# A change to a kernel

A Trainium2 kernel in raw Bass. Each change is traced through the code before it is run; then its result is given, and at the end why.

## The inputs

From the reference program:

~~~python
D_MODEL = 2048
BATCH = 1
SEQ = 256
DEPTH = 1
D_RNN = 2048
RNN_BLOCKS = 16
RNN_BLOCK_W = D_RNN // RNN_BLOCKS
CONV_W = 4
LRU_C = 8.0
HEAD_DIM = 128
HEADS_PER_GROUP = 8
DILATED_GROUPS = ((128, 1), (512, 4), (2048, 16))
N_GROUPS = len(DILATED_GROUPS)
N_ATTN_HEADS = N_GROUPS * HEADS_PER_GROUP
D_QKV = N_ATTN_HEADS * HEAD_DIM
D_ATTN_OUT = HEADS_PER_GROUP * HEAD_DIM
ATTN_BLOCK = 128
ROPE_THETA = 500000.0
ROT_DIM = HEAD_DIM // 4
NORM_EPS = 1e-6
SPLIT_SIZES = (D_RNN, D_RNN, D_QKV, D_QKV, D_QKV, D_ATTN_OUT, D_MODEL, D_MODEL)
D_IN_TOTAL = 2 * D_RNN + 3 * D_QKV + D_ATTN_OUT + 2 * D_MODEL
DEPTH_2 = 2
CTX_LEN = 256
GRID_W = 64
D_MIX = D_MODEL
ATT_WIDTH = D_MIX // 2
POOL_WIDTH = D_MIX // 4
CONV_WIDTH = D_MIX - ATT_WIDTH - POOL_WIDTH
ATT_HEADS = 8
ATT_HD = ATT_WIDTH // (2 * ATT_HEADS)
ATT_VD = 2 * ATT_HD
POOL_WINDOWS = (2, 4, 8, 16)
POOL_GROUPS = len(POOL_WINDOWS)
POOL_GD = POOL_WIDTH // POOL_GROUPS
CONV_K = 31
Q_BLOCK = 128
EPS = 1e-6
def setup_inputs(seed=0):
    out = dict(first_inputs(seed))
    for name, value in second_inputs(seed + 1).items():
        if name != "x":
            out[name + "_2"] = value
    return out
def setup_inputs(seed=0):
    import zlib
    import numpy as np
    out = dict(_drawn_inputs(seed))
    spreads = {}
    factors = {'b_rg': 8.0,
     'b_ig': 8.0,
     'ln_post_g': 3.881,
     'b_mod_2': 4.352,
     'norm_g_2': 5.092,
     'lambda_q1_2': 6.335,
     'lambda_k1_2': 6.06,
     'lambda_q2_2': 7.448,
     'lambda_k2_2': 64.0,
     'subln_g_2': 23.649,
     'pool_scale_2': 8.0,
     'b_dw_2': 34.087,
     'conv_ln_g_2': 32.185,
     'conv_ln_b_2': 64.0}
    for name, (base, spread) in spreads.items():
        noise = np.random.default_rng([zlib.crc32(name.encode()), seed]).standard_normal(out[name].shape)
        drawn = base * np.exp(spread * noise) if base else spread * noise
        out[name] = jnp.asarray(drawn.astype(out[name].dtype))
    for name, factor in factors.items():
        out[name] = (out[name] * factor).astype(out[name].dtype)
    return out
~~~

## The kernel

This version passes the check below. Parts that the changes do not touch are left out, as marked.

~~~python
from contextlib import ExitStack
import math
import concourse.bass as bass
from concourse import mybir
F32 = mybir.dt.float32
F32R = mybir.dt.float32r
ALU = mybir.AluOpType
ACT = mybir.ActivationFunctionType
AX = mybir.AxisListType
ds = bass.ds
P = 128
T = 256
NT = T // P
D = 2048
KT = D // P
CH = 512
EPS = 1e-6
D_RNN = 2048
HG = 8
# ... lines 20 to 24 left out
AG_COL = V_COL + D_QKV
GR_COL = AG_COL + HG * P
GA_COL = GR_COL + D
TAPS1 = 4
SCALE1 = float(P) ** -0.5
LK, SK = 4, 2
NLOAD, NSPLIT = 4, 4
IT1 = 4
# ... lines 33 to 40 stand in the diff
HP = H2 // 2
POOL_W = D // 4
GD = POOL_W // 4
TAPS2 = 31
HALO = TAPS2 // 2
PADW = 16
# ... lines 47 to 54 left out
        self.sem, self.base, self.n = sem, 0, 0
    def link(self, ins):
        ins.then_inc(self.sem, 1)
        self.n += 1
        return self.base + self.n
# ... lines 60 to 68 left out
def build_program(nc, t, out):
    with ExitStack() as ctx:
        KB = 1024
        base = nc.sbuf_base + (-nc.sbuf_base) % 64
        def at(name, off, shape, dt=F32):
            return nc.alloc_sbuf_tensor_at(name, shape, dt, offset=base + off)
        def sem(name):
            return ctx.enter_context(nc.semaphore(name))
        raw = at("raw", 0, [P, NLOAD, LK, CH])
        w_hi = at("w_hi", 32 * KB, [P, NSPLIT, SK, CH], F32R)
        w_lo = at("w_lo", 48 * KB, [P, NSPLIT, SK, CH], F32R)
# ... lines 80 to 82 left out
        cols_b = at("cols_b", c0 + 1024, [P, P])
# ... lines 84 to 90 left out
        h_hi = at("h_hi", regH, [P, KT, T], F32R)
        h_lo = at("h_lo", regH + 16 * KB, [P, KT, T], F32R)
        u_hi = at("u_hi", regU, [P, KT, T], F32R)
        u_lo = at("u_lo", regU + 16 * KB, [P, KT, T], F32R)
        o_hi = at("o_hi", regO, [P, HG, T], F32R)
        o_lo = at("o_lo", regO + 8 * KB, [P, HG, T], F32R)
        rt = 152 * KB
# ... lines 98 to 110 left out
        sg = at("sg", o3, [P, 4, T])
# ... lines 112 to 119 left out
        m_hi = at("m_hi", rt, [P, KT, T], F32R)
        m_lo = at("m_lo", rt + 16 * KB, [P, KT, T], F32R)
        sig = at("sig", rt + 32 * KB, [P, NT, CH])
        mm = at("mm", rt + 36 * KB, [P, NT, CH])
        mt = at("mt", rt + 40 * KB, [P, NT, CH])
# ... lines 125 to 127 left out
        y_tc = at("y_tc", regU, [P, NT, D])
        x_res = at("x_res", regU + 16 * KB, [P, NT, D])
        g_bc = at("g_bc", regO, [P, D])
        rows_a = at("rows_a", rt + 24 * KB, [P, P])
        rows_b = at("rows_b", rt + 24 * KB + 512, [P, P])
# ... lines 133 to 150 stand in the diff
        stg = at("stg", rt, [P, NT, CH])
        stg2 = at("stg2", rt + 4 * KB, [P, NT, CH])
# ... lines 153 to 178 left out
        gbc = at("gbc", rt + 8 * KB, [P, D])
        ytmp = at("ytmp", rt, [P, NT, CH])
# ... lines 181 to 187 stand in the diff
        LAM, NRM, CV, CCV, BDW, PSC = 0, 16, 48, 64, 80, 88
        raw_ready = [sem(f"raw_ready{i}") for i in range(NLOAD)]
        hi_ready, lo_ready, split_used = (sem(n) for n in ("hi_ready", "lo_ready", "split_used"))
        const_in, x_in, rows_in = sem("const_in"), sem("x_in"), sem("rows_in")
        colsT, cols_ready, sp_ready, spn_ready = sem("colsT"), sem("cols_ready"), sem("sp_ready"), sem("spn_ready")
# ... lines 193 to 196 left out
        roped, qkT_ps, qkT_sb, scores_ps, masked, negmax, probs = (
            sem(n) for n in ("roped", "qkT_ps", "qkT_sb", "scores_ps", "masked", "negmax", "probs"))
        pT_ps, pT_sb, pv_ps, og_ready, oT_ps, oT_hi, oT_lo = (
            sem(n) for n in ("pT_ps", "pT_sb", "pv_ps", "og_ready", "oT_ps", "oT_hi", "oT_lo"))
# ... lines 201 to 203 left out
        gate_read, branch_read, merged, mT_ps, m_hi_r, m_lo_r = (
            sem(n) for n in ("gate_read", "branch_read", "merged", "mT_ps", "m_hi_r", "m_lo_r"))
        y_dve, y_act, out_done = sem("y_dve"), sem("y_act"), sem("out_done")
# ... lines 207 to 212 left out
            def at(self, name, value):
                use = self.use - (name == "roped")
                return self.sems[name], self.totals[name] * use + value
# ... lines 216 to 223 stand in the diff
            xr_in=32, ev_act=STRAIGHT + 2 * HP, ev_dve=STRAIGHT + 2 * HP,
# ... lines 225 to 230 left out
        STREAMS = [("c0", 0, 1, False, True), ("x0", 0, 0, True, True), ("c1", 1, 1, False, False), ("x1", 1, 0, True, True)]
        whole = uses("s", WHOLE, 3)
        ST = [whole[0], whole[1], uses("ctx", dict(xr_in=32, ev_act=4, ev_dve=4, kT_ps=2, kT_sb=4), 1)[0], whole[2]]
        w1 = t["w_in"][0]
        def ktiles(w, lg, cols):
            return w[lg * LK * P:(lg + 1) * LK * P, cols].rearrange("(k p) n -> p k n", p=P)
        def load(sp, lg0, n, first_use, pieces):
            slot = n % NLOAD
            if not first_use:
# ... lines 240 to 250 stand in the diff
            return pieces
        class Turns:
            def __init__(self, start, turn, per):
                assert start % 8 == 0 and per % 8 == 0
                self.sg = start + turn * per
                self.lg = start // 2 + turn * (per // 2)
                self.uses = start // 8 + turn * (per // 8)
        def hi(act, q, n, fresh=False):
            slot = (n // 2) % NLOAD
            if n % 2 == 0:
                act.wait_ge(raw_ready[slot], 32 * (q.uses + n // 8 + 1))
            if not fresh:
                act.wait_ge(split_used, q.sg + (n - NSPLIT + 1))
            act.activation(w_hi[:, n % NSPLIT], raw[:, slot, (n % 2) * SK:(n % 2) * SK + SK],
                           ACT.Copy).then_inc(hi_ready, 1)
        def lo(dve, q, n):
            slot = (n // 2) % NLOAD
            dve.wait_ge(hi_ready, q.sg + (n + 1))
            dve.tensor_tensor(w_lo[:, n % NSPLIT], raw[:, slot, (n % 2) * SK:(n % 2) * SK + SK],
                              w_hi[:, n % NSPLIT].bitcast(F32), ALU.subtract).then_inc(lo_ready, 1)
        def products(pe, q, n, pair, k0, a_hi, a_lo, start, stop):
            pe.wait_ge(lo_ready, q.sg + (n + 1))
            s = n % NSPLIT
            for k in range(SK):
                for m in range(NT):
                    tok = slice(m * P, (m + 1) * P)
                    b, e = start and k == 0, stop and k == SK - 1
                    pe.matmul(acc[pair][m][:, :], a_hi[:, k0 + k, tok], w_hi[:, s, k], start=b, stop=False)
                    pe.matmul(acc[pair][m][:, :], a_hi[:, k0 + k, tok], w_lo[:, s, k], start=False, stop=False)
                    last = pe.matmul(acc[pair][m][:, :], a_lo[:, k0 + k, tok], w_hi[:, s, k], start=False, stop=e)
            last.then_inc(split_used, 1)
        Q1 = lambda turn: Turns(0, turn, SG1)
# ... lines 283 to 299 stand in the diff
        lam_init = [0.8 - 0.6 * math.exp(-0.3 * l) for l in range(LAYERS)]
        block = ctx.enter_context(nc.Block())
        @block.sync
        def _(sp):
# ... lines 304 to 325 left out
            def iteration(it, first):
# ... lines 327 to 332 left out
                for c in range(CH1):
                    for g in range(4):
                        if c in ranges:
                            cols = [ds(b + 256 * it, 256) for b in ranges[c]]
                            pieces = two_ranges(w1, g, cols)
                        else:
                            pieces = halves(w1, g, ds((0 if c == 0 else D_RNN) + CH * it, CH))
                        load(sp, q.lg, 4 * c + g, first and c == 0, pieces)
                    if c == 0:
                        gate_weights(it, first)
# ... lines 343 to 366 stand in the diff
                if not whole:
                    for c in range(4):
                        for g in range(4):
                            load(sp, QA(s).lg, 4 * c + g, False, halves(w, g, slice(K2 + CH * c, K2 + CH * (c + 1))))
                    return
                for c, col in enumerate((AC, BC, UP, GP, GC)):
                    for g in range(4):
                        load(sp, QA(s).lg, 4 * c + g, False, halves(w, g, slice(col, col + CH)))
                with sp.Fori(0, HP) as p:
                    for c, cols in enumerate(((0, K2), (V2, G2))):
                        for g in range(4):
                            load(sp, QP(s, p).lg, 4 * c + g, False, two_ranges(w, g, [ds(b + 256 * p, 256) for b in cols]))
                with sp.Fori(0, NCH // 2) as i2:
# ... lines 380 to 402 stand in the diff
                    pool.wait_ge(y_act, NCH)
                else:
                    pool.wait_ge(*ST[1].at("res", 2 * NCH * NT))
                    pool.wait_ge(*ST[1].at("sink", 32))
                    pool.wait_ge(*ST[1].at("conv", 4))
                pool.dma_start(rows_c[0:TAPS2 * 4, :], t["w_dw_2"][l].rearrange("j (k p) -> (j k) p", p=P)).then_inc(M["wdw_in"], 16)
                for i, name in enumerate(("lambda_q1_2", "lambda_k1_2", "lambda_q2_2", "lambda_k2_2")):
# ... lines 410 to 425 stand in the diff
                    pool.wait_ge(y_dve, NCH + NT)
                    for m in range(NT):
                        pool.dma_start(x_mid[m * P:(m + 1) * P, :], x_res[:, m]).then_inc(x1_out, 16)
                    src = t["ctx_2"][0]
                elif s == 1:
                    pool.wait_ge(x1_out, 32)
                    src = x_mid
                elif s == 2:
                    src = c_mid
# ... lines 435 to 451 left out
                def link(ins):
                    nonlocal n
                    ins.then_inc(S["win"], 1)
                    n += 1
                    pool.wait_ge(*S.at("win", n))
# ... lines 457 to 477 left out
            def ends(s):
# ... lines 479 to 483 left out
                pool.dma_start(lng[:, :], t["conv_ln_g_2"][l:l + 1].to_broadcast([P, CH])).then_inc(S["fin_in"], 16)
                pool.dma_start(lnb[:, :], t["conv_ln_b_2"][l:l + 1].to_broadcast([P, CH])).then_inc(S["fin_in"], 16)
                pool.wait_ge(*S.at("yc_lo", 1))
                src = t["ctx_2"][0] if s == 0 else x_mid
# ... lines 488 to 495 stand in the diff
                    dst = out
                else:
                    pool.wait_ge(*S.at("res", 2 * NCH * NT))
                    dst = c_mid if s == 0 else x_mid
# ... lines 500 to 506 stand in the diff
            ends(0)
            source(1)
# ... lines 509 to 515 stand in the diff
# ... lines 516 to 518 left out
        def _(pe):
# ... lines 520 to 675 left out
            pe.wait_ge(u_lo_r, IT1)
            def t_merged(n):
                pe.wait_ge(merged, 2 * n + 2)
                for j in range(4):
                    for m in range(NT):
# ... lines 681 to 745 stand in the diff
# ... lines 746 to 757 left out
            def stream(s):
# ... lines 759 to 914 left out
                with pe.Fori(0, NCH // 2) as i2:
                    q = QO(s, i2)
                    for half in range(2):
                        if half == 0:
                            pe.wait_ge(*S.at("res", 2 * NT * (2 * i2)))
                        else:
# ... lines 921 to 934 stand in the diff
# ... lines 935 to 938 left out
        def _(act):
# ... lines 940 to 1066 left out
            softmax_exp(last_it)
# ... lines 1068 to 1094 stand in the diff
                act.activation(xr[:, m], y_tc[:, m], ACT.Square, accum_out=small[:, m:m + 1]).then_inc(ss_ready, 1)
            act.wait_ge(ms_ready, 2)
# ... lines 1097 to 1114 stand in the diff
                S = ST[s]
# ... lines 1116 to 1134 left out
            def stream(s):
# ... lines 1136 to 1269 left out
                act.activation(u_hi[:, 12:16, :], ycv[:, :, :], ACT.Copy).then_inc(S["yc_hi"], 1)
                with act.Fori(0, NCH // 2) as i2:
                    for n in range(16):
                        hi(act, QO(s, i2), n)
# ... lines 1274 to 1289 stand in the diff
            stream(3)
            act.wait_ge(*ST[3].at("res", 2 * NCH * NT))
# ... lines 1292 to 1296 left out
        def _(dve):
# ... lines 1298 to 1332 left out
            def seq(ins):
                step.link(ins)
                step.wait(dve)
# ... lines 1336 to 1505 left out
            row_max(last_it)
# ... lines 1507 to 1542 stand in the diff
                step.link(dve.scalar_tensor_tensor(out=y_tc[:, m], in0=y_tc[:, m], scalar=small[:, 6 + m:7 + m],
                                                   in1=g_bc[:, :], op0=ALU.mult, op1=ALU.mult))
            step.wait(dve)
            for m in range(NT):
# ... lines 1547 to 1572 stand in the diff
                dve.tensor_reduce(sm[:, 0:2], lamv[:, 0:4:2], AX.X, ALU.add).then_inc(M["lam_p"], 1)
                dve.wait_ge(*M.at("lam_e", 1))
                seq(dve.tensor_tensor(sm[:, 4:5], sm[:, 3:4], sm[:, 2:3], ALU.subtract))
                seq(dve.tensor_scalar(sm[:, 4:5], sm[:, 4:5], lam_init[l], None, ALU.subtract))
# ... lines 1577 to 1585 stand in the diff
                for n in range(32):
                    lo(dve, q, n)
                    if n in (11, 19):
                        c = n // 8 - 1
                        dve.wait_ge(split_used, STR_SG[s] + 8 * (c + 1))
# ... lines 1591 to 1598 left out
            def stream(s):
# ... lines 1600 to 1651 left out
                    dve.tensor_tensor(u_lo[:, k, :], pair_of(X[2]), u_hi[:, k, :].bitcast(F32), ALU.subtract).then_inc(S["o_lo"], 1)
# ... lines 1653 to 1805 left out
                def residual(n, half):
# ... lines 1807 to 1809 left out
                        dve.tensor_tensor(ytmp[:, m], acc[half][m][:, :], gbc[:, c], ALU.mult).then_inc(S["res"], 1)
                    dve.wait_ge(*S.at("res", 2 * NT * n + NT))
                    for m in range(NT):
                        dve.tensor_tensor(xo[:, m, c], xo[:, m, c], ytmp[:, m], ALU.add).then_inc(S["res"], 1)
                with dve.Fori(0, NCH // 2) as i2:
                    for n in range(16):
                        lo(dve, QO(s, i2), n)
# ... lines 1817 to 1828 stand in the diff
            stream(3)
# ... lines 1830 to 1835 left out
def constants():
# ... lines 1837 to 1854 left out
    tok = np.arange(T)
    ang2 = np.stack([(p.astype(np.float32)[:, None] * inv2[None, :]).astype(np.float32) for p in (tok // 64, tok % 64)], 1)
    axial = np.stack([np.cos(ang2), np.sin(ang2)]).astype(np.float32)
    axial = np.ascontiguousarray(axial.reshape(2, NT, P, 32).transpose(2, 0, 1, 3))
    select = np.array([[1, 0], [0, 1], [1, 0], [0, 1], [1, 1]], np.float32)
    half = np.array([1, 2, 4, 8])[:, None]
    count = np.minimum(tok[None, :] + half, T) - np.maximum(tok[None, :] - half, 0)
    recip = (np.float32(1.0) / count.astype(np.float32)).astype(np.float32)[None]
    return {"axial_table": axial, "mod_select": select, "window_reciprocals": recip, "identity": np.eye(P, dtype=np.float32), "rope_table": rope, "dilated_masks": masks}
# ... lines 1864 to 1881 left out
~~~

## The check

Each version is built for the chip and then run in the instruction-level simulator with its race detector on. The run must end, and the outputs must be finite and agree with the reference within bounds. A version can fail by a data race, a semaphore race, a deadlock, NaN or inf, wrong values, a read of memory that it has not written, or a refusal by the build. The simulator fills memory that was never written with NaN and refuses most reads of bytes that still belong to an earlier tile.

## Change 1, to the kernel above

~~~diff
--- before.py
+++ after.py
@@ -33,8 +33,20 @@
 CH1 = 7
 SG1 = CH1 * KT // SK
 LG1 = SG1 // 2
-SG2 = 28
 NCH = D // CH
+BIG2, MODS2 = 28, 48
+SG2 = BIG2 + MODS2
+MCH = 12
+ORDER2 = []
+for _g in range(SG2 // 2):
+    _big = [k * (SG2 // 2 - 1) // (BIG2 // 2) for k in range(BIG2 // 2)]
+    _n = sum(p < _g for p in _big)
+    ORDER2 += [(_g in _big, 2 * (_n if _g in _big else _g - _n) + j) for j in range(2)]
+BODY2 = [(big, i + half * (0 if big else MODS2)) for half in range(2) for big, i in ORDER2]
+def big_at(half, i):
+    return half * SG2 + ORDER2.index((True, i))
+def mod_at(c):
+    return BODY2.index((False, 8 * c + 7))
 LAYERS = 2
 ATT = D // 2
 H2 = 8
@@ -133,18 +145,18 @@
         cm = c0 + 1792
         wdw = at("wdw", cm, [P, TAPS2 * 4])
         rope2 = at("rope2", cm + 512, [P, 2, NT, 32])
-        modcol = at("modcol", cm + 1024, [P, 3 * KT, 2])
-        acol = at("acol", cm + 1408, [P, KT])
-        sel = at("sel", cm + 1472, [P, 2])
-        smod = at("smod", cm + 1536, [P, KT, 4], F32R)
-        scs = at("scs", cm + 1792, [P, 2 * KT])
-        lamv = at("lamv", cm + 1920, [P, 4, 64])
-        subln2 = at("subln2", cm + 2944, [P, 2, P])
-        sm = at("sm", cm + 3968, [P, 64])
-        bns = at("bns", cm + 4224, [P, NT, 6])
+        modcol = at("modcol", cm + 1024, [P, LAYERS * 2 * KT, 2])
+        acol = at("acol", cm + 1536, [P, KT])
+        sel = at("sel", cm + 1600, [P, 2])
+        smod = at("smod", cm + 1664, [P, KT, 4], F32R)
+        scs = at("scs", cm + 1920, [P, 2 * KT])
+        lamv = at("lamv", cm + 2048, [P, 4, 64])
+        subln2 = at("subln2", cm + 3072, [P, 2, P])
+        sm = at("sm", cm + 4096, [P, 64])
+        bns = at("bns", cm + 4352, [P, NT, 6])
         rows_c = at("rows_c", rt + 50 * KB, [P, P])
-        modchunk = at("modchunk", rt + 32 * KB, [P, 2, CH])
-        mrow = at("mrow", rt + 36 * KB, [P, 2, CH])
+        modchunk = at("modchunk", rt + 44 * KB, [P, 2, CH])
+        mrow = at("mrow", rt + 48 * KB, [P, 2, CH])
         kc = at("kc", regO, [P, H2, T])
         vc = at("vc", regO + 8 * KB, [P, NT, H2 * P])
         H = KB // 2
@@ -181,7 +193,7 @@
         fbc = at("fbc", regO, [P, D])
         x_mid = nc.dram_tensor("x_mid", (T, D), F32, kind="Internal").ap()
         c_mid = nc.dram_tensor("c_mid", (T, D), F32, kind="Internal").ap()
-        m_mid = nc.dram_tensor("m_mid", (2, 3 * D), F32, kind="Internal").ap()
+        m_mid = nc.dram_tensor("m_mid", (LAYERS, 2, D), F32, kind="Internal").ap()
         acc = [[ctx.enter_context(nc.psum_tensor(f"acc{a}{b}", [P, CH], F32)) for b in range(NT)] for a in range(2)]
         X = [ctx.enter_context(nc.psum_tensor(f"aux{a}", [P, CH], F32)) for a in range(4)]
         LNPRE, CONVW, CONVB, BRG, BIG = 0, 16, 80, 96, 112
@@ -216,8 +228,10 @@
         def uses(prefix, totals, count):
             sems = {n: sem(f"{prefix}_{n}") for n in totals}
             return [Signals(sems, totals, i) for i in range(count)]
-        MOD = uses("mod", dict(bias_in0=16 * 6, bias_in1=16 * 6, chunk=12, cols_ps=12, rows_ps=12, cols=12, rows=12, rows_out0=16 * 6, rows_out1=16 * 6,
-                               wdw_in=16, wdw_ps=1, small_in=96, lam_p=1, lam_e=1), LAYERS)
+        mod_chunk, mod_sel, mod_read = sem("mod_chunk"), sem("mod_sel"), sem("mod_read")
+        bias_in = [sem(f"bias_in{i}") for i in range(2)]
+        gate_out = [sem(f"gate_out{i}") for i in range(2)]
+        MOD = uses("mod", dict(wdw_in=16, wdw_ps=1, small_in=96, lam_p=1, lam_e=1), LAYERS)
         cv_sig, smod_r = sem("cv_sig"), sem("smod_r")
         cm_in, x1_out, res1_in, final_in = sem("cm_in"), sem("x1_out"), sem("res1_in"), sem("final_in")
         WHOLE = dict(
@@ -240,11 +254,10 @@
                 sp.wait_ge(lo_ready, 2 * (lg0 + n - NLOAD) + 2)
             for dst, src in pieces(slot):
                 sp.dma_start(dst, src).then_inc(raw_ready[slot], 16)
+        def whole_rows(src):
+            return lambda slot: [(raw[:, slot, 2 * j:2 * j + 2, :], src[:, 2 * j:2 * j + 2, :]) for j in (1, 0)]
         def halves(w, lg, cols):
-            def pieces(slot):
-                src = ktiles(w, lg, cols)
-                return [(raw[:, slot, 2 * j:2 * j + 2, :], src[:, 2 * j:2 * j + 2, :]) for j in (1, 0)]
-            return pieces
+            return whole_rows(ktiles(w, lg, cols))
         def two_ranges(w, lg, cols):
             def pieces(slot):
                 return [(raw[:, slot, :, 256 * j:256 * (j + 1)], ktiles(w, lg, cols[j])) for j in range(2)]
@@ -283,17 +296,14 @@
         S2 = IT1 * SG1
         Q2 = lambda turn: Turns(S2, turn, 2 * SG2)
         S3 = S2 + NCH * SG2
-        Q3 = lambda turn: Turns(S3, turn, 8)
+        Q3 = Turns(S3, 0, 8)
         at_sg = S3 + NCH * 8
-        MOD_SG, STR_SG = [], []
+        STR_SG = []
         for k in range(LAYERS):
-            MOD_SG.append(at_sg)
-            at_sg += 12 * 8
             for whole in (True, True) if k == 0 else (False, True):
                 STR_SG.append(at_sg)
                 at_sg += (STRAIGHT * 8 + HP * SGP + NCH * 8) if whole else 4 * 8
         END_SG = at_sg
-        QM = lambda l, i2: Turns(MOD_SG[l], i2, 16)
         QA = lambda s: Turns(STR_SG[s], 0, 8)
         QP = lambda s, p: Turns(STR_SG[s] + STRAIGHT * 8, p, SGP)
         QO = lambda s, i2: Turns(STR_SG[s] + STRAIGHT * 8 + HP * SGP, i2, 16)
@@ -343,24 +353,22 @@
             iteration(0, True)
             with sp.Fori(1, IT1) as it:
                 iteration(it, False)
-            def out_chunk(q, half, n):
-                for i, (w, count, col) in enumerate(((w1, 4, GR_COL), (t["w_rnn_out"][0], 4, 0),
-                                                     (w1, 4, GA_COL), (t["w_attn_out"][0], 2, 0))):
-                    at0 = (0, 4, 8, 12)[i]
-                    for g in range(count):
-                        load(sp, q.lg, 14 * half + at0 + g, False, halves(w, g, ds(col + CH * n, CH)))
             with sp.Fori(0, NCH // 2) as i2:
-                for half in range(2):
-                    out_chunk(Q2(i2), half, 2 * i2 + half)
-            with sp.Fori(0, NCH) as n:
+                for g in range(SG2):
+                    big, i = BODY2[2 * g]
+                    if big:
+                        k = i // 2
+                        w, col = ((w1, GR_COL), (t["w_rnn_out"][0], 0), (w1, GA_COL), (t["w_attn_out"][0], 0))[k // 4]
+                        n = 2 * i2 + 2 * g // SG2
+                        pieces = halves(w, k % 4, ds(col + CH * n, CH))
+                    else:
+                        c, k = i // 8, i // 2 % 4
+                        rows = t["w_mod_2"][ds(i2, 1), LK * P * k:LK * P * (k + 1), CH * c:CH * (c + 1)]
+                        pieces = whole_rows(rows.rearrange("l (k p) n -> p (l k) n", p=P))
+                    load(sp, Q2(i2).lg, g, False, pieces)
+            for n in range(NCH):
                 for g in range(4):
-                    load(sp, Q3(n).lg, g, False, halves(t["w_o"][0], g, ds(CH * n, CH)))
-            def modulation(l):
-                w = t["w_mod_2"][l]
-                with sp.Fori(0, 6) as i2:
-                    for half in range(2):
-                        for g in range(4):
-                            load(sp, QM(l, i2).lg, 4 * half + g, False, halves(w, g, ds(CH * (2 * i2 + half), CH)))
+                    load(sp, Q3.lg, 4 * n + g, False, halves(t["w_o"][0], g, slice(CH * n, CH * (n + 1))))
             def stream(s):
                 _, l, kind, _, whole = STREAMS[s]
                 w = t["w_in_2"][l]
@@ -380,23 +388,32 @@
                     for half in range(2):
                         for g in range(4):
                             load(sp, QO(s, i2).lg, 4 * half + g, False, halves(t["w_out_2"][l], g, ds(CH * (2 * i2 + half), CH)))
-            modulation(0)
-            stream(0)
-            stream(1)
-            modulation(1)
-            stream(2)
-            stream(3)
+            for s in range(len(STREAMS)):
+                stream(s)
         @block.gpsimd
         def _(pool):
             pool.wait_ge(xn_ready, 2)
             pool.memset(rx[:, :, 0:PAD], 0.0).then_inc(pad_ready, 1)
+            pool.wait_ge(split_used, S2 + 4)
+            pool.dma_start(rope2[:, :, :, :], t["axial_table"]).then_inc(cm_in, 16)
+            pool.dma_start(sel[0:5, :], t["mod_select"]).then_inc(cm_in, 16)
+            with pool.Fori(0, LAYERS) as l:
+                def gate_rows(c):
+                    pool.wait_ge(mod_read, MCH * l + c + 1)
+                    pool.dma_start(m_mid[ds(l, 1), :, CH * (c - 8):CH * (c - 7)].rearrange("l v n -> (l v) n"),
+                                   mrow[0:2, c % 2, :]).then_inc(gate_out[c % 2], 16)
+                for c in range(MCH):
+                    pool.wait_ge(mod_sel, MCH * l + max(c - 1, 0))
+                    pool.dma_start(modchunk[4:5, c % 2, :], t["b_mod_2"][ds(l, 1), CH * c:CH * (c + 1)]).then_inc(bias_in[c % 2], 16)
+                    if c >= 10:
+                        gate_rows(c - 2)
+                gate_rows(10)
+                gate_rows(11)
             pool.wait_ge(split_used, S3)
             pool.dma_start(g_bc[:, :], t["ln_post_g"].to_broadcast([P, D])).then_inc(res1_in, 16)
             for m in range(NT):
                 pool.dma_start(x_res[:, m], t["x"][0][m * P:(m + 1) * P, :]).then_inc(res1_in, 16)
-            pool.dma_start(rope2[:, :, :, :], t["axial_table"]).then_inc(cm_in, 16)
-            pool.dma_start(sel[0:5, :], t["mod_select"]).then_inc(cm_in, 16)
-            def modulation(l):
+            def layer_vectors(l):
                 M = MOD[l]
                 if l == 0:
                     pool.wait_ge(y_dve, NCH)
@@ -410,16 +427,6 @@
                     pool.dma_start(lamv[:, i], t[name][l:l + 1].to_broadcast([P, 64])).then_inc(M["small_in"], 16)
                 for i in range(2):
                     pool.dma_start(subln2[:, i], t["subln_g_2"][l:l + 1].to_broadcast([P, P])).then_inc(M["small_in"], 16)
-                for n in range(12):
-                    if n >= 2:
-                        pool.wait_ge(*M.at("rows_ps", n - 1))
-                    pool.dma_start(modchunk[4:5, n % 2, :], t["b_mod_2"][l:l + 1, CH * n:CH * (n + 1)]).then_inc(M[f"bias_in{n % 2}"], 16)
-                    if n >= 2:
-                        pool.wait_ge(*M.at("rows", n - 1))
-                        pool.dma_start(m_mid[:, CH * (n - 2):CH * (n - 1)], mrow[0:2, n % 2, :]).then_inc(M[f"rows_out{n % 2}"], 16)
-                for n in (12, 13):
-                    pool.wait_ge(*M.at("rows", n - 1))
-                    pool.dma_start(m_mid[:, CH * (n - 2):CH * (n - 1)], mrow[0:2, n % 2, :]).then_inc(M[f"rows_out{n % 2}"], 16)
             def source(s):
                 S = ST[s]
                 if s == 0:
@@ -488,8 +495,8 @@
                 for m in range(NT):
                     pool.dma_start(xo[:, m], src[m * P:(m + 1) * P, :]).then_inc(S["res_in"], 16)
                 for i in range(2):
-                    pool.wait_ge(*MOD[l].at(f"rows_out{i}", 16 * 6))
-                pool.dma_start(gbc[:, :], m_mid[kind:kind + 1, 2 * D:3 * D].to_broadcast([P, D])).then_inc(S["res_in"], 16)
+                    pool.wait_ge(gate_out[i], 16 * 2 * LAYERS)
+                pool.dma_start(gbc[:, :], m_mid[l, kind:kind + 1, :].to_broadcast([P, D])).then_inc(S["res_in"], 16)
                 if s == 3:
                     pool.dma_start(fbc[:, :], t["final_g_2"].rearrange("(a n) -> a n", a=1).to_broadcast([P, D])).then_inc(final_in, 16)
                     pool.wait_ge(*S.at("res", 2 * NCH * NT + 2))
@@ -500,7 +507,7 @@
                 for m in range(NT):
                     pool.dma_start(dst[m * P:(m + 1) * P, :], xo[:, m]).then_inc(S["sink"], 16)
                 pool.wait_ge(*S.at("sink", 32))
-            modulation(0)
+            layer_vectors(0)
             source(0)
             windows(0)
             pairs(0)
@@ -509,7 +516,7 @@
             windows(1)
             pairs(1)
             ends(1)
-            modulation(1)
+            layer_vectors(1)
             source(2)
             source(3)
             windows(3)
@@ -681,65 +688,75 @@
                         last = pe.transpose(X[j // 2][:, (2 * (j % 2) + m) * P:(2 * (j % 2) + m + 1) * P],
                                             mm[:, m, j * P:(j + 1) * P], ident[:, :])
                 last.then_inc(mT_ps, 1)
+            def mod_products(i2, q, n, i):
+                c, g, s = i // 8, i % 8, n % NSPLIT
+                if g == 0:
+                    pe.wait_ge(mod_chunk, MCH * i2 + max(c - 1, 0))
+                pe.wait_ge(lo_ready, q.sg + (n + 1))
+                for k in range(SK):
+                    a, x = smod[:, 2 * g + k, :], X[2 + c % 2][0:4, :]
+                    pe.matmul(x, a, w_hi[:, s, k], start=g == 0 and k == 0, stop=False)
+                    last = pe.matmul(x, a, w_lo[:, s, k], start=False, stop=g == 7 and k == 1)
+                last.then_inc(split_used, 1)
+            def mod_sums(i2, c, merged_before):
+                pe.wait_ge(mod_chunk, MCH * i2 + c + 1)
+                pe.wait_ge(bias_in[c % 2], 16 * (MCH // 2 * i2 + c // 2 + 1))
+                pe.wait_ge(mod_read, MCH * i2 + c)
+                pe.wait_ge(m_lo_r, 2 * (2 * i2 + merged_before))
+                if c < 8:
+                    for j in range(4):
+                        last = pe.matmul(X[0][:, 2 * j:2 * j + 2], modchunk[0:5, c % 2, j * P:(j + 1) * P], sel[0:5, :],
+                                         start=True, stop=True)
+                else:
+                    last = pe.matmul(X[0][0:2, :], sel[0:5, :], modchunk[0:5, c % 2, :], start=True, stop=True)
+                last.then_inc(mod_sel, 1)
+            pe.wait_ge(cm_in, 32)
+            pe.wait_ge(smod_r, 1)
+            SUMS, TM = 6, 5
             with pe.Fori(0, NCH // 2) as i2:
-                for half in range(2):
-                    q = Q2(i2)
-                    chunk = 2 * i2 + half
-                    n = SG2 * half
-                    for i, (a, b, count) in enumerate(((h_hi, h_lo, 8), (u_hi, u_lo, 8), (h_hi, h_lo, 8), (o_hi, o_lo, 4))):
-                        pe.wait_ge((gate_read, branch_read)[i % 2], 2 * chunk + i // 2)
-                        for g in range(count):
-                            products(pe, q, n, i % 2, 2 * g, a, b, g == 0, g == count - 1)
-                            n += 1
-                    pe.wait_ge(m_lo_r, 2 * chunk)
-                    t_merged(chunk)
+                q = Q2(i2)
+                def sides(n):
+                    for half in range(2):
+                        if n == big_at(half, BIG2 - 1) + TM:
+                            pe.wait_ge(mod_read, MCH * i2 + sum(mod_at(c) + SUMS < n for c in range(MCH)))
+                            pe.wait_ge(m_lo_r, 2 * (2 * i2 + half))
+                            t_merged(2 * i2 + half)
+                    for c in range(MCH):
+                        if n == mod_at(c) + SUMS:
+                            mod_sums(i2, c, sum(big_at(h, BIG2 - 1) + TM <= n for h in range(2)))
+                for n, (big, i) in enumerate(BODY2):
+                    sides(n)
+                    if not big:
+                        mod_products(i2, q, n, i)
+                        continue
+                    part, g = i // 8, i % 8
+                    a, b = ((h_hi, h_lo), (u_hi, u_lo), (h_hi, h_lo), (o_hi, o_lo))[part]
+                    if g == 0:
+                        pe.wait_ge((gate_read, branch_read)[part % 2], 2 * (2 * i2 + n // SG2) + part // 2)
+                    products(pe, q, n, part % 2, 2 * g, a, b, g == 0, i in (7, 15, 23, 27))
+                for n in range(2 * SG2, 2 * SG2 + 16):
+                    sides(n)
             pe.wait_ge(m_lo_r, 2 * NCH)
-            with pe.Fori(0, NCH) as n:
-                q = Q3(n)
-                pe.wait_ge(y_dve, n)
-                pe.wait_ge(y_act, n)
+            for n in range(NCH):
+                if n >= 2:
+                    pe.wait_ge(y_dve, n - 1)
+                    pe.wait_ge(y_act, n - 1)
                 for g in range(8):
-                    products(pe, q, g, 0, 2 * g, m_hi, m_lo, g == 0, g == 7)
+                    products(pe, Q3, 8 * n + g, n % 2, 2 * g, m_hi, m_lo, g == 0, g == 7)
             def eight(x0, src, of):
                 for j in range(4):
                     for m in range(NT):
                         last = pe.transpose(X[x0 + j // 2][:, (2 * (j % 2) + m) * P:(2 * (j % 2) + m + 1) * P],
                                             src[:, m, j * P:(j + 1) * P], ident[:, :])
                 return last
-            def modulation(l):
+            def layer_vectors(l):
                 M = MOD[l]
                 pe.wait_ge(*M.at("wdw_in", 16))
-                if l == 0:
-                    pe.wait_ge(m_lo_r, 2 * NCH)
-                    pe.wait_ge(cm_in, 32)
-                    pe.wait_ge(y_dve, NCH)
-                    pe.wait_ge(y_act, NCH)
-                    pe.wait_ge(smod_r, 1)
-                else:
-                    pe.wait_ge(*ST[1].at("res", 2 * NCH * NT))
+                pe.wait_ge(m_lo_r, 2 * NCH) if l == 0 else pe.wait_ge(*ST[1].at("res", 2 * NCH * NT))
+                pe.wait_ge(mod_read, MCH * LAYERS)
+                pe.wait_ge(y_dve, NCH)
+                pe.wait_ge(y_act, NCH)
                 pe.transpose(X[3][:, 0:TAPS2 * 4], rows_c[0:TAPS2 * 4, :], ident[0:TAPS2 * 4, 0:TAPS2 * 4]).then_inc(M["wdw_ps"], 1)
-                with pe.Fori(0, 6) as i2:
-                    q = QM(l, i2)
-                    for half in range(2):
-                        n = 2 * i2 + half
-                        for g in range(8):
-                            sgn = 8 * half + g
-                            pe.wait_ge(lo_ready, q.sg + (sgn + 1))
-                            s = sgn % NSPLIT
-                            for k in range(SK):
-                                a = smod[:, 2 * g + k, :]
-                                pe.matmul(acc[half][0][0:4, :], a, w_hi[:, s, k], start=g == 0 and k == 0, stop=False)
-                                last = pe.matmul(acc[half][0][0:4, :], a, w_lo[:, s, k], start=False, stop=g == 7 and k == 1)
-                            last.then_inc(split_used, 1)
-                        pe.wait_ge(*M.at("chunk", n + 1))
-                        pe.wait_ge(*M.at(f"bias_in{half}", 16 * (i2 + 1)))
-                        pe.wait_ge(*M.at("cols", n))
-                        pe.wait_ge(*M.at("rows", n))
-                        for j in range(4):
-                            last = pe.matmul(X[0][:, 2 * j:2 * j + 2], modchunk[0:5, half, j * P:(j + 1) * P], sel[0:5, :],
-                                             start=True, stop=True)
-                        last.then_inc(M["cols_ps"], 1)
-                        pe.matmul(X[1][0:2, :], sel[0:5, :], modchunk[0:5, half, :], start=True, stop=True).then_inc(M["rows_ps"], 1)
             def context_keys(s):
                 S = ST[s]
                 q = QA(s)
@@ -921,14 +938,14 @@
                             pe.wait_ge(*S.at("res", 2 * NT * (2 * i2)))
                         for g in range(8):
                             products(pe, q, 8 * half + g, half, 2 * g, u_hi, u_lo, g == 0, g == 7)
-            modulation(0)
+            layer_vectors(0)
             norm_transposes(8)
             pe.wait_ge(nlo, 16)
             stream(0)
             norm_transposes(16)
             pe.wait_ge(nlo, 24)
             stream(1)
-            modulation(1)
+            layer_vectors(1)
             norm_transposes(24)
             pe.wait_ge(nlo, 32)
             context_keys(2)
@@ -1068,27 +1085,43 @@
             pT_copy(last_it, 0)
             pT_copy(last_it, 1)
             oT_copy(last_it)
+            act.wait_ge(masked, 6 * IT1)
+            act.activation(scs[:, :], cols_b[:, CV:CV + 2 * KT], ACT.Sigmoid).then_inc(cv_sig, 1)
             with act.Fori(0, NCH // 2) as i2:
-                for half in range(2):
-                    chunk = 2 * i2 + half
-                    for n in range(SG2 * half, SG2 * half + SG2):
-                        hi(act, Q2(i2), n)
-                        r = n - SG2 * half
-                        if r in (9, 25):
-                            i = (r - 9) // 16
-                            act.wait_ge(split_used, S2 + SG2 * chunk + 16 * i + 8)
-                            act.wait_ge(branch_read, 2 * chunk + i)
-                            act.activation(sig[:, 0], acc[0][0][:, :], ACT.Sigmoid)
-                            act.activation(sig[:, 1], acc[0][1][:, :], ACT.Sigmoid).then_inc(gate_read, 1)
-                    for j in range(2):
-                        act.wait_ge(mT_ps, chunk + 1)
-                        act.activation(m_hi[:, ds(4 * chunk + 2 * j, 2), :], X[j][:, :].rearrange("p (a c) -> p a c", a=2),
-                                       ACT.Copy).then_inc(m_hi_r, 1)
-            with act.Fori(0, NCH) as n:
-                for g in range(8):
-                    hi(act, Q3(n), g)
-                act.wait_ge(split_used, S3 + 8 * n + 8)
-                act.activation(y_tc[:, 1, ds(CH * n, CH)], acc[0][1][:, :], ACT.Copy).then_inc(y_act, 1)
+                q = Q2(i2)
+                def sides(n):
+                    for half in range(2):
+                        chunk = 2 * i2 + half
+                        for i in range(2):
+                            end = big_at(half, 16 * i + 7)
+                            if n == end + 2:
+                                act.wait_ge(split_used, q.sg + (end + 1))
+                                act.wait_ge(branch_read, 2 * chunk + i)
+                                act.activation(sig[:, 0], acc[0][0][:, :], ACT.Sigmoid)
+                                act.activation(sig[:, 1], acc[0][1][:, :], ACT.Sigmoid).then_inc(gate_read, 1)
+                        if n == big_at(half, BIG2 - 1) + 8:
+                            for j in range(2):
+                                act.wait_ge(mT_ps, chunk + 1)
+                                act.activation(m_hi[:, ds(4 * chunk + 2 * j, 2), :], X[j][:, :].rearrange("p (a c) -> p a c", a=2),
+                                               ACT.Copy).then_inc(m_hi_r, 1)
+                    for c in range(8, MCH):
+                        if n == mod_at(c) + 9:
+                            act.wait_ge(mod_sel, MCH * i2 + c + 1)
+                            act.wait_ge(gate_out[c % 2], 16 * (2 * i2 + (c - 8) // 2))
+                            act.activation(mrow[0:2, c % 2, :], X[0][0:2, :], ACT.Copy).then_inc(mod_read, 1)
+                for n in range(2 * SG2):
+                    hi(act, q, n)
+                    sides(n)
+                for n in range(2 * SG2, 2 * SG2 + 16):
+                    sides(n)
+            for n in range(8 * NCH):
+                hi(act, Q3, n)
+                if n >= 8 and n % 8 == 2:
+                    c = n // 8 - 1
+                    act.wait_ge(split_used, S3 + 8 * c + 8)
+                    act.activation(y_tc[:, 1, CH * c:CH * (c + 1)], acc[c % 2][1][:, :], ACT.Copy).then_inc(y_act, 1)
+            act.wait_ge(split_used, S3 + 8 * NCH)
+            act.activation(y_tc[:, 1, CH * (NCH - 1):], acc[1][1][:, :], ACT.Copy).then_inc(y_act, 1)
             act.wait_ge(y_dve, NCH)
             act.wait_ge(y_act, NCH)
             for m in range(NT):
@@ -1097,18 +1130,8 @@
             act.activation(small[:, 4:6], small[:, 2:4], ACT.Sqrt).then_inc(sd_ready, 1)
             def pair_of(x, v):
                 return x[:, :].rearrange("p (a c) -> p a c", a=2)
-            def modulation(l):
+            def layer_vectors(l):
                 M = MOD[l]
-                if l == 0:
-                    act.activation(scs[:, :], cols_b[:, CV:CV + 2 * KT], ACT.Sigmoid).then_inc(cv_sig, 1)
-                with act.Fori(0, 6) as i2:
-                    for half in range(2):
-                        n = 2 * i2 + half
-                        for g in range(8):
-                            hi(act, QM(l, i2), 8 * half + g)
-                        act.wait_ge(*M.at("rows_ps", n + 1))
-                        act.wait_ge(*M.at(f"rows_out{half}", 16 * i2))
-                        act.activation(mrow[0:2, half, :], X[1][0:2, :], ACT.Copy).then_inc(M["rows"], 1)
                 act.wait_ge(*M.at("lam_p", 1))
                 act.activation(sm[:, 2:4], sm[:, 0:2], ACT.Exp).then_inc(M["lam_e"], 1)
             def context_keys(s):
@@ -1274,16 +1297,16 @@
             def normal(s):
                 norm_stats(s + 2, *ST[s].at("xr_in", 32))
                 norm_hi(s + 1)
-            modulation(0)
+            layer_vectors(0)
             act.wait_ge(y_dve, NCH + NT)
-            act.wait_ge(split_used, MOD_SG[0])
+            act.wait_ge(split_used, STR_SG[0])
             normal(0)
             stream(0)
             act.wait_ge(split_used, STR_SG[1])
             normal(1)
             stream(1)
-            modulation(1)
-            act.wait_ge(split_used, MOD_SG[1])
+            layer_vectors(1)
+            act.wait_ge(split_used, STR_SG[2])
             normal(2)
             context_keys(2)
             normal(3)
@@ -1507,36 +1530,62 @@
             gate_o(last_it, 0)
             gate_o(last_it, 1)
             o_low(last_it)
+            dve.wait_ge(cv_sig, 1)
+            seq(dve.tensor_tensor(scs[:, :], scs[:, :], cols_b[:, CV:CV + 2 * KT], ALU.mult))
+            sv = scs[:, :].rearrange("p (v k) -> p k v", v=2)
+            seq(dve.tensor_copy(smod[:, :, 0:2], sv))
+            dve.tensor_tensor(smod[:, :, 2:4], sv, smod[:, :, 0:2].bitcast(F32), ALU.subtract).then_inc(smod_r, 1)
             with dve.Fori(0, NCH // 2) as i2:
                 step.enter(i2, 2 * 2)
-                for half in range(2):
-                    chunk = 2 * i2 + half
-                    for n in range(SG2 * half, SG2 * half + SG2):
-                        lo(dve, Q2(i2), n)
-                        if n - SG2 * half == 18:
-                            dve.wait_ge(split_used, S2 + SG2 * chunk + 16)
+                q = Q2(i2)
+                def sides(n):
+                    for half in range(2):
+                        chunk = 2 * i2 + half
+                        end = big_at(half, 15)
+                        if n == end + 3:
+                            dve.wait_ge(split_used, q.sg + (end + 1))
                             dve.wait_ge(gate_read, 2 * chunk + 1)
                             dve.wait_ge(mT_ps, chunk)
                             step.link(dve.tensor_tensor(mm[:, 0], sig[:, 0], acc[1][0][:, :], ALU.mult))
                             dve.tensor_tensor(mm[:, 1], sig[:, 1], acc[1][1][:, :], ALU.mult).then_inc(branch_read, 1)
-                    dve.wait_ge(split_used, S2 + SG2 * chunk + 28)
-                    dve.wait_ge(gate_read, 2 * chunk + 2)
-                    step.link(dve.tensor_tensor(mt[:, 0], sig[:, 0], acc[1][0][:, :], ALU.mult))
-                    dve.tensor_tensor(mt[:, 1], sig[:, 1], acc[1][1][:, :], ALU.mult).then_inc(branch_read, 1)
-                    dve.wait_ge(branch_read, 2 * chunk + 2)
-                    for m in range(NT):
-                        dve.tensor_tensor(mm[:, m], mm[:, m], mt[:, m], ALU.add).then_inc(merged, 1)
-                    for j in range(2):
-                        dve.wait_ge(m_hi_r, 2 * chunk + j + 1)
-                        k = ds(4 * chunk + 2 * j, 2)
-                        dve.tensor_tensor(m_lo[:, k, :], X[j][:, :].rearrange("p (a c) -> p a c", a=2),
-                                          m_hi[:, k, :].bitcast(F32), ALU.subtract).then_inc(m_lo_r, 1)
+                        end = big_at(half, BIG2 - 1)
+                        if n == end + 3:
+                            dve.wait_ge(split_used, q.sg + (end + 1))
+                            dve.wait_ge(gate_read, 2 * chunk + 2)
+                            step.link(dve.tensor_tensor(mt[:, 0], sig[:, 0], acc[1][0][:, :], ALU.mult))
+                            dve.tensor_tensor(mt[:, 1], sig[:, 1], acc[1][1][:, :], ALU.mult).then_inc(branch_read, 1)
+                            dve.wait_ge(branch_read, 2 * chunk + 2)
+                            for m in range(NT):
+                                dve.tensor_tensor(mm[:, m], mm[:, m], mt[:, m], ALU.add).then_inc(merged, 1)
+                        if n == end + 9:
+                            for j in range(2):
+                                dve.wait_ge(m_hi_r, 2 * chunk + j + 1)
+                                k = ds(4 * chunk + 2 * j, 2)
+                                dve.tensor_tensor(m_lo[:, k, :], X[j][:, :].rearrange("p (a c) -> p a c", a=2),
+                                                  m_hi[:, k, :].bitcast(F32), ALU.subtract).then_inc(m_lo_r, 1)
+                    for c in range(MCH):
+                        if n == mod_at(c) + 3:
+                            dve.wait_ge(split_used, q.sg + (mod_at(c) + 1))
+                            dve.wait_ge(mod_sel, MCH * i2 + max(c - 1, 0))
+                            dve.tensor_copy(modchunk[0:4, c % 2, :], X[2 + c % 2][0:4, :]).then_inc(mod_chunk, 1)
+                        if c < 8 and n == mod_at(c) + 9:
+                            dve.wait_ge(mod_sel, MCH * i2 + c + 1)
+                            dve.tensor_copy(modcol[:, ds(2 * KT * i2 + 4 * c, 4), :],
+                                            X[0][:, 0:8].rearrange("p (a c) -> p a c", a=4)).then_inc(mod_read, 1)
+                for n in range(2 * SG2):
+                    lo(dve, q, n)
+                    sides(n)
+                for n in range(2 * SG2, 2 * SG2 + 16):
+                    sides(n)
             step.leave(NCH // 2)
-            with dve.Fori(0, NCH) as n:
-                for g in range(8):
-                    lo(dve, Q3(n), g)
-                dve.wait_ge(split_used, S3 + 8 * n + 8)
-                dve.tensor_copy(y_tc[:, 0, ds(CH * n, CH)], acc[0][0][:, :]).then_inc(y_dve, 1)
+            for n in range(8 * NCH):
+                lo(dve, Q3, n)
+                if n >= 8 and n % 8 == 2:
+                    c = n // 8 - 1
+                    dve.wait_ge(split_used, S3 + 8 * c + 8)
+                    dve.tensor_copy(y_tc[:, 0, CH * c:CH * (c + 1)], acc[c % 2][0][:, :]).then_inc(y_dve, 1)
+            dve.wait_ge(split_used, S3 + 8 * NCH)
+            dve.tensor_copy(y_tc[:, 0, CH * (NCH - 1):], acc[1][0][:, :]).then_inc(y_dve, 1)
             rstd_of(1)
             dve.wait_ge(res1_in, 48)
             for m in range(NT):
@@ -1547,26 +1596,10 @@
                 dve.tensor_tensor(x_res[:, m], x_res[:, m], y_tc[:, m], ALU.add).then_inc(y_dve, 1)
             def pair_of(x):
                 return x[:, :].rearrange("p (a c) -> p a c", a=2)
-            def modulation(l):
+            def layer_vectors(l):
                 M = MOD[l]
-                if l == 0:
-                    dve.wait_ge(cv_sig, 1)
-                    seq(dve.tensor_tensor(scs[:, :], scs[:, :], cols_b[:, CV:CV + 2 * KT], ALU.mult))
-                    sv = scs[:, :].rearrange("p (v k) -> p k v", v=2)
-                    seq(dve.tensor_copy(smod[:, :, 0:2], sv))
-                    dve.tensor_tensor(smod[:, :, 2:4], sv, smod[:, :, 0:2].bitcast(F32), ALU.subtract).then_inc(smod_r, 1)
                 dve.wait_ge(*M.at("wdw_ps", 1))
                 seq(dve.tensor_copy(wdw[:, :], X[3][:, 0:TAPS2 * 4]))
-                with dve.Fori(0, 6) as i2:
-                    for half in range(2):
-                        n = 2 * i2 + half
-                        for g in range(8):
-                            lo(dve, QM(l, i2), 8 * half + g)
-                        dve.wait_ge(split_used, MOD_SG[l] + 8 * n + 8)
-                        dve.wait_ge(*M.at("rows_ps", n))
-                        dve.tensor_copy(modchunk[0:4, half, :], acc[half][0][0:4, :]).then_inc(M["chunk"], 1)
-                        dve.wait_ge(*M.at("cols_ps", n + 1))
-                        dve.tensor_copy(modcol[:, ds(8 * i2 + 4 * half, 4), :], X[0][:, 0:8].rearrange("p (a c) -> p a c", a=4)).then_inc(M["cols"], 1)
                 dve.wait_ge(*M.at("small_in", 96))
                 lv = lamv[:, :, :].rearrange("p (a b) c -> p a b c", a=2)
                 seq(dve.tensor_tensor(lamv[:, 0:4:2], lv[:, :, 0], lv[:, :, 1], ALU.mult))
@@ -1577,9 +1610,9 @@
                 seq(dve.tensor_scalar(subln2[:, :, :], subln2[:, :, :], 1.0 - lam_init[l], None, ALU.mult))
             def normal(s):
                 _, l, kind, _, _ = STREAMS[s]
-                seq(dve.scalar_tensor_tensor(out=acol[:, :], in0=modcol[:, KT:2 * KT, kind], scalar=1.0,
+                seq(dve.scalar_tensor_tensor(out=acol[:, :], in0=modcol[:, (2 * l + 1) * KT:(2 * l + 2) * KT, kind], scalar=1.0,
                                              in1=cols_b[:, NRM + KT * l:NRM + KT * (l + 1)], op0=ALU.add, op1=ALU.mult))
-                norm(s + 1, s + 2, lambda ct: acol[:, ct:ct + 1], lambda ct: modcol[:, ct, kind:kind + 1])
+                norm(s + 1, s + 2, lambda ct: acol[:, ct:ct + 1], lambda ct: modcol[:, 2 * KT * l + ct, kind:kind + 1])
             def context_keys(s):
                 S = ST[s]
                 q = QA(s)
@@ -1817,12 +1850,12 @@
                         if n % 8 == 7:
                             dve.wait_ge(*S.at("res_in", 48))
                             residual(2 * i2 + n // 8, n // 8)
-            modulation(0)
+            layer_vectors(0)
             normal(0)
             stream(0)
             normal(1)
             stream(1)
-            modulation(1)
+            layer_vectors(1)
             normal(2)
             context_keys(2)
             normal(3)
~~~

### Trace

1. Hunks in order.
- Constants: `SG2` goes 28 to 76; `ORDER2`, `BODY2`, `big_at` and `mod_at` interleave modulation products with the big ones.
- SBUF: `modcol` grows and its neighbours shift; `modchunk` and `mrow` move to rt+44 KB and rt+48 KB.
- DRAM: `m_mid` becomes `(LAYERS, 2, D)`.
- Semaphores: `mod_chunk`, `mod_sel`, `mod_read`, `bias_in`, `gate_out` replace most of `MOD`.
- Turn bases: `Q3` is one turn; `MOD_SG` and `QM` go.
- sync: one stream of 76 load groups per `i2`, then 16 for `w_o`.
- gpsimd: `rope2` and `sel` load earlier, followed by a bias and gate loop.
- `ends` waits on `gate_out`.
- PE: `mod_products` into X[2]/X[3], `mod_sums` into X[0], `t_merged` in `sides`; `w_o` alternates acc pairs.
- ACT and DVE: matching `sides`; `scs` and `smod` made before the loop.
- `normal` indexes `modcol` by layer.

2. The order table. `_big` is k*37//13 for k = 0..13: 0, 2, 5, 8, 11, 14, 17, 19, 22, 25, 28, 31, 34, 37. `mod_at` gives 13, 25, 37, 49, 61, 73, then 89, 101, 113, 125, 137, 149. `big_at(0, ...)` for 7, 15, 23, 27 gives 17, 39, 63, 75. `BODY2` has 152 entries with modulation indices 0..95, which is twelve chunks of eight. `i2` has two values and LAYERS is 2, so `ds(i2, 1)` names the layer. The table is consistent.

3. Turn bases. SG1 = 7*16/2 = 56 and S2 = 4*56 = 224. One turn of `Q2` is 152, a multiple of 8. S3 = 224 + 4*76 = 528, also a multiple of 8. `Q3` with n up to 31 uses raw use counts S3//8 + n//8 + 1, matching the loads at `4 * n + g`. No disagreement.

4. Constant space. `modcol` is 64*2*4 = 512 bytes, cm+1024 to cm+1536; then `acol` to 1600, `sel` to 1608, `smod` 1664 to 1920, `scs` to 2048, `lamv` to 3072, `subln2` to 4096, `sm` to 4352, `bns` to 4400. None of these overlap. Growth is 128 bytes; the lines that place the next region are left out.

5. Does X[0] collide between `mod_sums` and `t_merged`? Sums run at n = 19, 31, 43, 55, 67, 79, 95, ..., 155, and `t_merged` at 80 and 156. At 80 PE waits `mod_read` for 6 chunks, and chunk 5 is read by DVE at 73+9 = 82. `hi` of 82 needs 79 products done and PE has done 80, so DVE reaches 82 and there is no cycle. At 156 PE needs twelve reads; ACT does the last at 158, before its `mT_ps` wait at 159. The sum at 95 waits `m_lo_r` for the merge at 80. Closed.

6. Can `mod_read`, raised by both DVE and ACT, be met by the wrong increment? Each `mod_sums` first waits `pe.wait_ge(mod_read, MCH * i2 + c)`, so increments come strictly one after another. Closed by that line.

7. `modchunk` reuse: DVE and the bias DMA for chunk c wait `mod_sel` at c-1, meaning sums through c-2 are done, which is the last reader of that parity. `bias_in[c % 2]` targets 6*i2 + c//2 + 1, reaching 6 per layer. Closed.

8. How does the modulation get started? PE, before its loop, has `pe.wait_ge(cm_in, 32)` and `pe.wait_ge(smod_r, 1)`. `smod_r` comes from DVE after `cv_sig`, and ACT raises `cv_sig` after `masked` reaches 24; none of these needs a phase-2 product. `cm_in` comes from the two gpsimd DMAs of `rope2` and `sel`, 16 each, the only increments printed.

9. What stands in front of those DMAs? `pool.wait_ge(split_used, S2 + 4)`, which is 228. `split_used` rises by one per call of `products` or `mod_products` on PE. Phase 1 contributes IT1*SG1 = 224. Is that count exact? Other lines take it as absolute: ACT waits `q.sg + (end + 1)` for the bank finished by product `end`, and `hi` of n waits `q.sg + (n - 3)`. With q.sg = 224 at the first turn, 224 is the count before the first phase-2 product.

10. Can PE give four more? The phase-2 products sit inside `pe.Fori(0, NCH // 2)`, after `pe.wait_ge(cm_in, 32)` in PE's program. PE therefore stops with `split_used` at 224. gpsimd stops at 228, with the `rope2` and `sel` DMAs unissued and `cm_in` at 0. Each waits on the other.

11. Could the other engines break it? ACT may run `hi` for n = 0..3 and then waits `split_used` 225. DVE follows with `lo` for the same four. SP fills its raw slots and then waits on `lo_ready`. None of them raises `split_used` or `cm_in`. Formerly the `cm_in` wait sat in the PE's `modulation(0)`, after all of phase 2, and gpsimd issued the DMAs at S3, reached without it. The move of PE's `cm_in` wait closes the cycle. The Trainium skill's page on debugging hangs names an unsatisfiable set of semaphore waits as a usual cause of a hang, which fits.

12. Remaining places. `mrow[:, 1]` starts at rt+50 KB, where `rows_c` also lies. The last `gate_rows(11)` reads partitions 0 and 1 there. The later `rows_c` DMA waits only `y_dve` and `y_act`, while ACT's last `gate_out[1]` wait is 48, not 64. The skill's page on DMA says a common queue does not order two DMAs, so this is a possible race, but it lies beyond the stall. The `w_o` loop with alternating pairs waits `y_dve` and `y_act` at n - 1 before reusing a pair, which is enough.

13. Weighing. The circular wait between PE on `cm_in` and gpsimd on `split_used` is met on every schedule at the entry to phase 2, before any `mrow` write. The `rows_c` overlap is later and never reached. The forecast is a hang.

Verdict before the run: it deadlocks (chance of passing: 4 in 100).

### Result

The version deadlocked.

~~~text
DeadlockException: Deadlock detected!
simulate(): machine quiescent with 7 timeline(s) still parked — deadlock:
  Core 0: PL waits for PE, PE waits for PL.
  The program has branches, so an instruction said to be still to come may never run.
  Core 0: PL is stuck at I-3179 (DMACopy, kernel.py:398): split_used (Sem106) is 224 and must be >= 228. PE I-5616 (Matmult, kernel.py:293) would add 1, but comes 16 instructions after I-5589, where PE is stuck; 527 more instructions would add to it.
  Core 0: PE is stuck at I-5589 (EventSemaphore, just after kernel.py:600): cm_in (Sem180) is 0 and must be >= 32. PL I-3179 (DMACopy, kernel.py:398) would add 16, but PL is stuck at it; 1 more instruction would add to it.
  Core 0: SP is stuck at I-23670 (FusedRegOps, just before kernel.py:256): lo_ready (Sem105) is 228 and must be >= 230. DVE I-18468 (TensorTensor, kernel.py:282) adds 1 on each pass of its loop, and DVE is stuck in that loop at I-18484; 527 more instructions would add to it.
  Core 0: DVE is stuck at I-18484 (TensorTensor, kernel.py:282): hi_ready (Sem104) is 228 and must be >= 229. ACT I-14615 (Activation, kernel.py:277) adds 1 on each pass of its loop, and ACT is stuck in that loop at I-14633; 527 more instructions would add to it.
  Core 0: ACT is stuck at I-14633 (Activation, kernel.py:277): split_used (Sem106) is 224 and must be >= 225. PE I-5616 (Matmult, kernel.py:293) would add 1, but comes 16 instructions after I-5589, where PE is stuck; 527 more instructions would add to it.
~~~

## Trying a fix

Step 10 found it: PL at `split_used` 224 of 228, PE at `cm_in` 0 of 32. Only `mod_sums` reads `sel`, so the wait belongs there, keeping the phase-1 guard. Step 12's `rows_c` overlap gets a wait for `gate_out[1]` at 64.

~~~diff
--- before.py
+++ after.py
@@ -419,4 +419,5 @@
                     pool.wait_ge(y_dve, NCH)
                     pool.wait_ge(y_act, NCH)
+                    pool.wait_ge(gate_out[1], 16 * 2 * LAYERS)
                 else:
                     pool.wait_ge(*ST[1].at("res", 2 * NCH * NT))
@@ -700,4 +701,5 @@
                 last.then_inc(split_used, 1)
             def mod_sums(i2, c, merged_before):
+                pe.wait_ge(cm_in, 32)
                 pe.wait_ge(mod_chunk, MCH * i2 + c + 1)
                 pe.wait_ge(bias_in[c % 2], 16 * (MCH // 2 * i2 + c // 2 + 1))
@@ -711,5 +713,4 @@
                     last = pe.matmul(X[0][0:2, :], sel[0:5, :], modchunk[0:5, c % 2, :], start=True, stop=True)
                 last.then_inc(mod_sel, 1)
-            pe.wait_ge(cm_in, 32)
             pe.wait_ge(smod_r, 1)
             SUMS, TM = 6, 5
~~~

The first sum runs at n = 19, so PE can raise `split_used` from 224 to 228 before it needs `cm_in`; gpsimd then issues both DMAs. The `gate_out[1]` wait asks for four DMAs of 16 that gpsimd issued earlier, so it adds no cycle. What remains is a fault in phase 2 or in left-out lines that the stall hid, such as a bank or region still in use; the printed counts agree, which makes a pass likely. Chance of passing: 77 in 100.

The patched version passed the check.

The run confirms that the wait cycle is gone, in the simulator and not on a chip. The patch cures it: PE asks for `cm_in` at the first sum, n = 19, past the four products that gpsimd needs. The repeats in later sums are already met. The `gate_out[1]` wait orders the `rows_c` load after the last gate row; no run tested it alone. "Only `mod_sums` reads `sel`" covers the printed lines. `cm_in` also counts the load of `rope2`, whose readers are in left-out lines.

## Why change 1 failed

The deciding rule comes from the code: a wait cannot be met by increments that lie behind it in a cycle of waits. Before the change, gpsimd waited for the products of phase 2 and PE asked for the tables only after them, so no cycle could form. A chip would hang too.

The trace in hindsight. Step 2 is false in its numbers: `BIG2 // 2` is 14, so the divisor is 14 and not 13. `_big` is 0, 2, 5, 7, 10, 13, 15, 18, 21, 23, 26, 29, 31, 34; `big_at(0, ...)` gives 15, 37, 59, 69, and `mod_at` gives 13, 25, 39, 51, 65, 75, then 89, 101, 115, 127, 141, 151. Step 5 inherits the error: `t_merged` runs at 74 and 150 and waits for 5 and 11 reads, and the sum at 81 is the first that waits for the merge at 74. The stall comes before any of these places, so the verdict does not rest on them. Steps 9 and 10 decided it, and they hold.

Step 12's arithmetic holds: `mrow` spans rt+48 KB to rt+52 KB, `rows_c` sits at rt+50 KB, and ACT's last `gate_out[1]` wait is 16 * 3 = 48 of 64. Its rule needs a limit: within one ring a later packet's write does come after an earlier packet's read. Nothing is ordered across engines, over which a DMA's packets may be spread, so the hazard stands. The patched version waits for the full 64; no run shows whether the check would have reported the overlap.

Step 8 counted only printed `cm_in` increments, and the message bears that out. The passing run goes through the places of steps 5 to 7 and found no stall or race there, although step 5 reached its conclusion with wrong positions.

To carry over. When a wait moves ahead of a loop, find the engine that raises its semaphore and check that no wait in front of that increment needs work from inside the loop, directly or through another engine. Compare the exact count reached before the loop with the count demanded.
